# Rescheduling of the output projection: earlier second products ahead of the pool switch, and the operand sums of the last loop prepared one trip ahead

A Trainium2 kernel in Tile, reviewed for correctness before it was run.

## The reference

~~~python
import math
import jax, jax.numpy as jnp
from jax import lax
import numpy as np
D_MODEL = 2048
BATCH = 1
SEQ = 2048
DEPTH = 1
N_MIXERS = 4
N_SWA = (DEPTH + 3) // N_MIXERS
N_RWKV = (DEPTH + 2) // N_MIXERS
N_MLSTM = (DEPTH + 1) // N_MIXERS
N_FOX = DEPTH // N_MIXERS
SWA_HEAD_DIM = 64
SWA_HEADS = D_MODEL // SWA_HEAD_DIM
SWA_KV_HEADS = SWA_HEADS // 8
SWA_GROUP = SWA_HEADS // SWA_KV_HEADS
SWA_WIDTH = SWA_HEADS * SWA_HEAD_DIM
SWA_KV_WIDTH = SWA_KV_HEADS * SWA_HEAD_DIM
SWA_IN = 2 * SWA_WIDTH + 2 * SWA_KV_WIDTH
SWA_WINDOW = 128
SWA_BLOCK = 128
REL_BUCKETS = 32
REL_MAX_DIST = 128
RWKV_HEAD_DIM = 64
RWKV_HEADS = D_MODEL // RWKV_HEAD_DIM
RWKV_DECAY_LORA = 96
RWKV_AAA_LORA = 96
RWKV_N_MIX = 6
MLSTM_HEADS = 8
MLSTM_V_DIM = D_MODEL // MLSTM_HEADS
MLSTM_QK_DIM = MLSTM_V_DIM // 2
MLSTM_QK_WIDTH = MLSTM_HEADS * MLSTM_QK_DIM
MLSTM_V_WIDTH = MLSTM_HEADS * MLSTM_V_DIM
MLSTM_IN = 2 * MLSTM_QK_WIDTH + 3 * MLSTM_V_WIDTH + 2 * MLSTM_HEADS
MLSTM_CHUNK = 128
FOX_HEAD_DIM = 64
FOX_HEADS = D_MODEL // FOX_HEAD_DIM
FOX_WIDTH = FOX_HEADS * FOX_HEAD_DIM
FOX_IN = 4 * FOX_WIDTH + FOX_HEADS
FOX_BLOCK = 128
RMS_EPS = 1e-6
GN_EPS = 64e-5
kernel_name = "hybrid_interleaved_swa_rwkv7_mlstm_fox"
def rms_norm(x, g):
    xf = x.astype(jnp.float32)
    y = xf * lax.rsqrt(jnp.mean(xf * xf, axis=-1, keepdims=True) + RMS_EPS)
    return (y * g.astype(jnp.float32)).astype(x.dtype)
def t5_bucket(dist):
    max_exact = REL_BUCKETS // 2
    d_f = jnp.maximum(dist, 1).astype(jnp.float32)
    large = max_exact + (jnp.log(d_f / max_exact) / math.log(REL_MAX_DIST / max_exact)
                         * (REL_BUCKETS - max_exact)).astype(jnp.int32)
    large = jnp.minimum(large, REL_BUCKETS - 1)
    return jnp.where(dist < max_exact, dist, large)
def swa_sink_mixer(h, w_in, q_gain, k_gain, sinks, rel_table, w_out):
    bsz, seq, _ = h.shape
    L = SWA_BLOCK
    nb = seq // L
    q, k, v, gate = jnp.split(h @ w_in, [SWA_WIDTH, SWA_WIDTH + SWA_KV_WIDTH,
                                         SWA_WIDTH + 2 * SWA_KV_WIDTH], axis=-1)
    q = rms_norm(q.reshape(bsz, seq, SWA_KV_HEADS, SWA_GROUP, SWA_HEAD_DIM), q_gain)
    k = rms_norm(k.reshape(bsz, seq, SWA_KV_HEADS, SWA_HEAD_DIM), k_gain)
    v = v.reshape(bsz, seq, SWA_KV_HEADS, SWA_HEAD_DIM)
    pad = ((0, 0), (L, 0), (0, 0), (0, 0))
    k_pad = jnp.pad(k, pad)
    v_pad = jnp.pad(v, pad)
    qi = jnp.arange(L)[:, None]
    kj = jnp.arange(2 * L)[None, :]
    dist = qi + L - kj
    in_band = (dist >= 0) & (dist < SWA_WINDOW)
    bias = rel_table.astype(jnp.float32)[t5_bucket(jnp.maximum(dist, 0))]
    bias = bias.transpose(2, 0, 1).reshape(SWA_KV_HEADS, SWA_GROUP, L, 2 * L)
    sink = sinks.astype(jnp.float32).reshape(SWA_KV_HEADS, SWA_GROUP, 1, 1)
    scale = SWA_HEAD_DIM ** -0.5
    q_blocks = q.reshape(bsz, nb, L, SWA_KV_HEADS, SWA_GROUP, SWA_HEAD_DIM).transpose(1, 0, 2, 3, 4, 5)
    def one_block(args):
        j, qj = args
        start = j * L
        kb = lax.dynamic_slice_in_dim(k_pad, start, 2 * L, axis=1)
        vb = lax.dynamic_slice_in_dim(v_pad, start, 2 * L, axis=1)
        s = jnp.einsum('bqhgd,bkhd->bhgqk', qj, kb).astype(jnp.float32) * scale + bias
        valid = in_band & (start - L + kj >= 0)
        s = jnp.where(valid, s, -jnp.inf)
        m = jnp.maximum(jnp.max(s, axis=-1, keepdims=True), sink)
        p = jnp.exp(s - m)
        p = p / (jnp.sum(p, axis=-1, keepdims=True) + jnp.exp(sink - m))
        return jnp.einsum('bhgqk,bkhd->bqhgd', p.astype(vb.dtype), vb)
    o = lax.map(one_block, (jnp.arange(nb), q_blocks))
    o = o.transpose(1, 0, 2, 3, 4, 5).reshape(bsz, seq, SWA_WIDTH)
    return (o * jax.nn.silu(gate)) @ w_out
def rwkv7_mixer(h, mix, w_in, w0, w_lora1, w_lora2, a0, a_lora1, a_lora2,
                k_k, k_a, r_k, gn_w, gn_b, w_out):
    bsz, seq, d = h.shape
    H, N = RWKV_HEADS, RWKV_HEAD_DIM
    f32 = jnp.float32
    xx = jnp.pad(h, ((0, 0), (1, 0), (0, 0)))[:, :-1] - h
    xm = h[None] + xx[None] * mix[:, None, None, :]
    r, k, v, g = jnp.einsum('cbsd,cde->cbse', xm[:4], w_in)
    w_pre = (w0 + jnp.tanh(xm[4] @ w_lora1) @ w_lora2).astype(f32)
    log_w = -jnp.exp(-jax.nn.softplus(-w_pre) - 0.5)
    a = jax.nn.sigmoid((a0 + (xm[5] @ a_lora1) @ a_lora2).astype(f32))
    def heads(t):
        return t.astype(f32).reshape(bsz, seq, H, N)
    r, k, v, a, log_w = heads(r), heads(k), heads(v), heads(a), heads(log_w)
    kk = k * k_k.astype(f32).reshape(H, N)
    kk = kk / jnp.maximum(jnp.sqrt(jnp.sum(kk * kk, axis=-1, keepdims=True)), 1e-12)
    k = k * (1.0 + (a - 1.0) * k_a.astype(f32).reshape(H, N))
    def step(state, inp):
        r_t, w_t, k_t, v_t, kk_t, a_t = inp
        sa = jnp.einsum('bhvk,bhk->bhv', state, -kk_t)
        state = (state * w_t[:, :, None, :]
                 + sa[..., None] * (kk_t * a_t)[:, :, None, :]
                 + v_t[..., None] * k_t[:, :, None, :])
        return state, jnp.einsum('bhvk,bhk->bhv', state, r_t)
    def tm(t):
        return t.transpose(1, 0, 2, 3)
    state0 = jnp.zeros((bsz, H, N, N), f32)
    _, y = lax.scan(step, state0, (tm(r), tm(jnp.exp(log_w)), tm(k), tm(v), tm(kk), tm(a)))
    y = tm(y)
    mu = jnp.mean(y, axis=-1, keepdims=True)
    var = jnp.mean(jnp.square(y - mu), axis=-1, keepdims=True)
    y = ((y - mu) * lax.rsqrt(var + GN_EPS)).reshape(bsz, seq, d) * gn_w + gn_b
    bonus = jnp.sum(r * k * r_k.astype(f32), axis=-1, keepdims=True) * v
    y = y + bonus.reshape(bsz, seq, d)
    return (y.astype(h.dtype) * jax.nn.silu(g)) @ w_out
def mlstm_mixer(h, w_in, b_i, b_f, h_gain, w_out):
    bsz, seq, _ = h.shape
    H, dk, dv, L = MLSTM_HEADS, MLSTM_QK_DIM, MLSTM_V_DIM, MLSTM_CHUNK
    nc = seq // L
    f32 = jnp.float32
    s1 = MLSTM_QK_WIDTH
    s2 = s1 + MLSTM_QK_WIDTH
    s3 = s2 + MLSTM_V_WIDTH
    s4 = s3 + MLSTM_V_WIDTH
    s5 = s4 + MLSTM_V_WIDTH
    s6 = s5 + H
    q, k, v, o_pre, gate, i_pre, f_pre = jnp.split(h @ w_in, [s1, s2, s3, s4, s5, s6], axis=-1)
    q = q.astype(f32).reshape(bsz, seq, H, dk) * dk ** -0.5
    k = k.astype(f32).reshape(bsz, seq, H, dk)
    v = v.astype(f32).reshape(bsz, seq, H, dv)
    i_log = (i_pre + b_i).astype(f32)
    f_log = jax.nn.log_sigmoid((f_pre + b_f).astype(f32))
    def chunks(t):
        t = t.reshape((bsz, nc, L) + t.shape[2:])
        return jnp.moveaxis(t, (1, 3), (0, 2))
    tri = jnp.tril(jnp.ones((L, L), dtype=bool))
    def chunk_step(carry, inp):
        C, n, m = carry
        qc, kc, vc, ic, fc = inp
        b = jnp.cumsum(fc, axis=-1)
        g = b[..., -1]
        dmat = jnp.where(tri, b[..., :, None] - b[..., None, :] + ic[..., None, :], -jnp.inf)
        inter = b + m[..., None]
        m_t = jnp.maximum(inter, jnp.max(dmat, axis=-1))
        w_intra = jnp.exp(dmat - m_t[..., None])
        w_inter = jnp.exp(inter - m_t)
        sw = jnp.einsum('bhtd,bhsd->bhts', qc, kc) * w_intra
        num = (w_inter[..., None] * jnp.einsum('bhvk,bhtk->bhtv', C, qc)
               + jnp.einsum('bhts,bhsv->bhtv', sw, vc))
        den = w_inter * jnp.einsum('bhk,bhtk->bht', n, qc) + jnp.sum(sw, axis=-1)
        h_t = num / jnp.maximum(jnp.abs(den), jnp.exp(-m_t))[..., None]
        decay_s = g[..., None] - b + ic
        m_new = jnp.maximum(g + m, jnp.max(decay_s, axis=-1))
        ws = jnp.exp(decay_s - m_new[..., None])
        carry_scale = jnp.exp(g + m - m_new)
        C = carry_scale[..., None, None] * C + jnp.einsum('bhs,bhsv,bhsk->bhvk', ws, vc, kc)
        n = carry_scale[..., None] * n + jnp.einsum('bhs,bhsk->bhk', ws, kc)
        return (C, n, m_new), h_t
    carry0 = (jnp.zeros((bsz, H, dv, dk), f32), jnp.zeros((bsz, H, dk), f32), jnp.zeros((bsz, H), f32))
    _, hs = lax.scan(chunk_step, carry0, (chunks(q), chunks(k), chunks(v), chunks(i_log), chunks(f_log)))
    hs = jnp.moveaxis(hs, (0, 2), (1, 3)).reshape(bsz, seq, H, dv)
    hs = rms_norm(hs, h_gain).reshape(bsz, seq, MLSTM_V_WIDTH).astype(h.dtype)
    return (hs * jax.nn.sigmoid(o_pre) * jax.nn.silu(gate)) @ w_out
def fox_mixer(h, w_in, b_f, q_gain, k_gain, w_out):
    bsz, seq, _ = h.shape
    H, dh, L = FOX_HEADS, FOX_HEAD_DIM, FOX_BLOCK
    nb = seq // L
    W = FOX_WIDTH
    q, k, v, gate, f_pre = jnp.split(h @ w_in, [W, 2 * W, 3 * W, 4 * W], axis=-1)
    q = rms_norm(q.reshape(bsz, seq, H, dh), q_gain)
    k = rms_norm(k.reshape(bsz, seq, H, dh), k_gain)
    v = v.reshape(bsz, seq, H, dh)
    log_f = jax.nn.log_sigmoid((f_pre + b_f).astype(jnp.float32))
    F = jnp.cumsum(log_f, axis=1).transpose(0, 2, 1)
    q_blocks = q.reshape(bsz, nb, L, H, dh).transpose(1, 0, 2, 3, 4)
    F_blocks = F.reshape(bsz, H, nb, L).transpose(2, 0, 1, 3)
    key_pos = jnp.arange(seq)
    scale = dh ** -0.5
    def one_block(args):
        j, qj, Fj = args
        s = (jnp.einsum('bqhd,bkhd->bhqk', qj, k).astype(jnp.float32) * scale
             + (Fj[..., :, None] - F[:, :, None, :]))
        q_pos = j * L + jnp.arange(L)
        s = jnp.where(key_pos[None, :] <= q_pos[:, None], s, -jnp.inf)
        p = jax.nn.softmax(s, axis=-1)
        return jnp.einsum('bhqk,bkhd->bqhd', p.astype(v.dtype), v)
    o = lax.map(one_block, (jnp.arange(nb), q_blocks, F_blocks))
    o = o.transpose(1, 0, 2, 3, 4).reshape(bsz, seq, W)
    return (o * jax.nn.silu(gate)) @ w_out
def setup_inputs(seed: int = 0) -> dict:
    key = jax.random.key(seed)
    keys = jax.random.split(key, 48)
    counter = [0]
    def next_key():
        kk = keys[counter[0]]
        counter[0] += 1
        return kk
    def nrm(shape, scale):
        return jax.random.normal(next_key(), shape, jnp.float32) * scale
    def gain(shape):
        return 1.0 + nrm(shape, 0.05)
    D = D_MODEL
    return {
        "x": nrm((BATCH, SEQ, D), 1.0),
        "rel_bias": nrm((REL_BUCKETS, SWA_HEADS), 0.2),
        "swa_norm": gain((N_SWA, D)),
        "swa_w_in": nrm((N_SWA, D, SWA_IN), D ** -0.5),
        "swa_q_gain": gain((N_SWA, SWA_HEAD_DIM)),
        "swa_k_gain": gain((N_SWA, SWA_HEAD_DIM)),
        "swa_sinks": nrm((N_SWA, SWA_HEADS), 0.5),
        "swa_w_out": nrm((N_SWA, SWA_WIDTH, D), SWA_WIDTH ** -0.5),
        "rwkv_norm": gain((N_RWKV, D)),
        "rwkv_mix": jax.random.uniform(next_key(), (N_RWKV, RWKV_N_MIX, D), jnp.float32),
        "rwkv_w_in": nrm((N_RWKV, 4, D, D), D ** -0.5),
        "rwkv_w0": -2.0 + nrm((N_RWKV, D), 1.0),
        "rwkv_w_lora1": nrm((N_RWKV, D, RWKV_DECAY_LORA), D ** -0.5),
        "rwkv_w_lora2": nrm((N_RWKV, RWKV_DECAY_LORA, D), 0.5 * RWKV_DECAY_LORA ** -0.5),
        "rwkv_a0": nrm((N_RWKV, D), 0.1),
        "rwkv_a_lora1": nrm((N_RWKV, D, RWKV_AAA_LORA), D ** -0.5),
        "rwkv_a_lora2": nrm((N_RWKV, RWKV_AAA_LORA, D), 0.5 * RWKV_AAA_LORA ** -0.5),
        "rwkv_k_k": 0.85 + nrm((N_RWKV, D), 0.05),
        "rwkv_k_a": 1.0 + nrm((N_RWKV, D), 0.05),
        "rwkv_r_k": nrm((N_RWKV, RWKV_HEADS, RWKV_HEAD_DIM), 0.1),
        "rwkv_gn_w": gain((N_RWKV, D)),
        "rwkv_gn_b": nrm((N_RWKV, D), 0.02),
        "rwkv_w_out": nrm((N_RWKV, D, D), D ** -0.5),
        "mlstm_norm": gain((N_MLSTM, D)),
        "mlstm_w_in": nrm((N_MLSTM, D, MLSTM_IN), D ** -0.5),
        "mlstm_b_i": nrm((N_MLSTM, MLSTM_HEADS), 0.1),
        "mlstm_b_f": 3.0 + nrm((N_MLSTM, MLSTM_HEADS), 0.5),
        "mlstm_h_gain": gain((N_MLSTM, MLSTM_HEADS, MLSTM_V_DIM)),
        "mlstm_w_out": nrm((N_MLSTM, MLSTM_V_WIDTH, D), MLSTM_V_WIDTH ** -0.5),
        "fox_norm": gain((N_FOX, D)),
        "fox_w_in": nrm((N_FOX, D, FOX_IN), D ** -0.5),
        "fox_b_f": 3.0 + nrm((N_FOX, FOX_HEADS), 0.5),
        "fox_q_gain": gain((N_FOX, FOX_HEAD_DIM)),
        "fox_k_gain": gain((N_FOX, FOX_HEAD_DIM)),
        "fox_w_out": nrm((N_FOX, FOX_WIDTH, D), FOX_WIDTH ** -0.5),
    }
def reference(x, rel_bias, swa_norm, swa_w_in, swa_q_gain, swa_k_gain, swa_sinks, swa_w_out,
              rwkv_norm, rwkv_mix, rwkv_w_in, rwkv_w0, rwkv_w_lora1, rwkv_w_lora2, rwkv_a0,
              rwkv_a_lora1, rwkv_a_lora2, rwkv_k_k, rwkv_k_a, rwkv_r_k, rwkv_gn_w, rwkv_gn_b,
              rwkv_w_out, mlstm_norm, mlstm_w_in, mlstm_b_i, mlstm_b_f, mlstm_h_gain, mlstm_w_out,
              fox_norm, fox_w_in, fox_b_f, fox_q_gain, fox_k_gain, fox_w_out):
    for layer in range(DEPTH):
        kind, idx = layer % N_MIXERS, layer // N_MIXERS
        if kind == 0:
            x = x + swa_sink_mixer(rms_norm(x, swa_norm[idx]), swa_w_in[idx], swa_q_gain[idx],
                                   swa_k_gain[idx], swa_sinks[idx], rel_bias, swa_w_out[idx])
        elif kind == 1:
            x = x + rwkv7_mixer(rms_norm(x, rwkv_norm[idx]), rwkv_mix[idx], rwkv_w_in[idx],
                                rwkv_w0[idx], rwkv_w_lora1[idx], rwkv_w_lora2[idx], rwkv_a0[idx],
                                rwkv_a_lora1[idx], rwkv_a_lora2[idx], rwkv_k_k[idx], rwkv_k_a[idx],
                                rwkv_r_k[idx], rwkv_gn_w[idx], rwkv_gn_b[idx], rwkv_w_out[idx])
        elif kind == 2:
            x = x + mlstm_mixer(rms_norm(x, mlstm_norm[idx]), mlstm_w_in[idx], mlstm_b_i[idx],
                                mlstm_b_f[idx], mlstm_h_gain[idx], mlstm_w_out[idx])
        else:
            x = x + fox_mixer(rms_norm(x, fox_norm[idx]), fox_w_in[idx], fox_b_f[idx],
                              fox_q_gain[idx], fox_k_gain[idx], fox_w_out[idx])
    return x
_drawn_inputs = setup_inputs
def setup_inputs(seed=0):
    import zlib
    import numpy as np
    out = dict(_drawn_inputs(seed))
    spreads = {}
    factors = {'rel_bias': 3.163,
     'swa_norm': 6.167,
     'swa_q_gain': 8.0,
     'swa_k_gain': 8.0,
     'swa_sinks': 192.846}
    for name, (base, spread) in spreads.items():
        noise = np.random.default_rng([zlib.crc32(name.encode()), seed]).standard_normal(out[name].shape)
        drawn = base * np.exp(spread * noise) if base else spread * noise
        out[name] = __import__('jax').numpy.asarray(drawn.astype(out[name].dtype))
    for name, factor in factors.items():
        out[name] = (out[name] * factor).astype(out[name].dtype)
    return out
~~~

## The kernel before

This version passed the check below.

~~~python
import math
from contextlib import ExitStack
import concourse.bass as bass
import concourse.tile as tile
from concourse import bass_utils, mybir
from concourse.masks import make_identity
from concourse._compat import with_exitstack
F32 = mybir.dt.float32
F32R = mybir.dt.float32r
I8 = mybir.dt.int8
AF = mybir.ActivationFunctionType
ALU = mybir.AluOpType
AX = mybir.AxisListType
P = 128
D = 2048
S = 2048
KT = D // P
HALF = 1024
NB = HALF // P
CH = 512
HEADS = 32
DH = 64
EPS = 1e-6
RAW = 4
NEG = -1e30
@with_exitstack
def swa_layer_kernel(ctx: ExitStack, tc: tile.TileContext, xT: bass.AP, x: bass.AP, w_in: bass.AP,
                     w_out: bass.AP, g_norm: bass.AP, q_gain: bass.AP, k_gain: bass.AP,
                     sinks: bass.AP, band: bass.AP, out: bass.AP):
    nc = tc.nc
    PSUM, DRAM = bass.MemoryType.PSUM, bass.MemoryType.DRAM
    const = ctx.enter_context(tc.tile_pool(name="const", bufs=1))
    big = ctx.enter_context(tc.tile_pool(name="big", bufs=2 * KT))
    st = ctx.enter_context(tc.tile_pool(name="st", bufs=2))
    evp = ctx.enter_context(tc.tile_pool(name="evp", bufs=4))
    attention = ctx.enter_context(ExitStack())
    at = attention.enter_context(tc.tile_pool(name="at", bufs=2))
    dram = ctx.enter_context(tc.tile_pool(name="dram", bufs=1, space=DRAM))
    ps_acc = ctx.enter_context(tc.tile_pool(name="ps_acc", bufs=4, space=PSUM))
    ps_s = ctx.enter_context(tc.tile_pool(name="ps_s", bufs=1, space=PSUM))
    ps_t = ctx.enter_context(tc.tile_pool(name="ps_t", bufs=1, space=PSUM))
    ps_o = ctx.enter_context(tc.tile_pool(name="ps_o", bufs=1, space=PSUM))
    k_sp = [dram.tile([2, P, S], F32, name=f"k_sp{g}") for g in range(4)]
    v_sp = [dram.tile([S, P], F32, name=f"v_sp{g}") for g in range(4)]
    o_sp = [dram.tile([2, P, KT, P], F32, name=f"o_sp{t}") for t in range(S // P // 2)]
    r_sp = [dram.tile([NB, P], F32, name=f"r_sp{c}") for c in range(2)]
    ident = const.tile([P, P], F32, name="ident")
    make_identity(nc, ident)
    maskU = const.tile([P, P], I8, name="maskU")
    nc.gpsimd.memset(maskU, 1)
    nc.gpsimd.affine_select(out=maskU, in_=maskU, pattern=[[1, P]], compare_op=ALU.is_gt,
                            fill=0.0, base=0, channel_multiplier=-1)
    negt = const.tile([P, 1], F32, name="negt")
    nc.gpsimd.memset(negt, NEG)
    mhalf = const.tile([P, 16], F32, name="mhalf")
    nc.gpsimd.memset(mhalf, -0.5)
    gT = const.tile([P, KT], F32, name="gT")
    ones = const.tile([P, 1], F32, name="ones")
    nc.gpsimd.memset(ones, 1.0)
    msum = const.tile([P, NB, 4], F32, name="msum")
    eps_t = const.tile([P, S // P], F32, name="eps_t")
    rstd = const.tile([P, S // P], F32, name="rstd")
    zero = nc.gpsimd.to_reg(0.0)
    def load_big(c, ks=range(KT), cuts=(0, HALF), xsq=None):
        hi, lo = [], []
        for k in ks:
            raw = st.tile([P, HALF], F32, tag="raw", name="raw", bufs=RAW)
            h = big.tile([P, HALF], F32R, tag="big", name="bigh")
            l = big.tile([P, HALF], F32R, tag="big", name="bigl")
            for a, b in zip(cuts, cuts[1:]):
                nc.sync.dma_start(out=raw[:, a:b], in_=xT[k * P:(k + 1) * P, c * HALF + a:c * HALF + b])
                nc.scalar.activation(out=h[:, a:b], in_=raw[:, a:b], func=AF.Copy, scale=gT[:, k:k + 1])
                nc.vector.scalar_tensor_tensor(out=l[:, a:b], in0=raw[:, a:b], scalar=gT[:, k:k + 1],
                                               in1=h[:, a:b].bitcast(F32), op0=ALU.mult, op1=ALU.subtract)
                if xsq:
                    square_sums(k, raw, a, b, xsq)
            hi.append(h)
            lo.append(l)
        return hi, lo
    def load_stat(src, qs=range(2), cuts=(0, HALF), between=None):
        parts = []
        for q in qs:
            raw = st.tile([P, HALF], F32, tag="raw", name="raw", bufs=RAW)
            for a, b in zip(cuts, cuts[1:]):
                nc.sync.dma_start(out=raw[:, a:b].rearrange("p (k c) -> p k c", c=P),
                                  in_=src[:, q * 8 + a // P:q * 8 + b // P, :])
                if between and a == 0:
                    between()
            parts += split_stat(raw, cuts)
        return parts
    def split_stat(raw, cuts=(0, HALF)):
        parts = []
        for n in range(2):
            h = st.tile([P, CH], F32R, tag="wh", name="wh", bufs=3)
            l = st.tile([P, CH], F32R, tag="wl", name="wl", bufs=3)
            for a, b in zip(cuts, cuts[1:]):
                a, b = max(a - n * CH, 0), min(b - n * CH, CH)
                if a < b:
                    r = raw[:, n * CH + a:n * CH + b]
                    nc.scalar.copy(out=h[:, a:b], in_=r)
                    nc.vector.tensor_tensor(out=l[:, a:b], in0=r, in1=h[:, a:b].bitcast(F32), op=ALU.subtract)
            parts.append((h, l))
        return parts
    def new_acc():
        return [ps_acc.tile([P, CH], F32, tag="acc", name="acc") for _ in range(2)]
    def gemm(stat, res, acc=None, ks=range(KT)):
        if acc is None:
            acc = new_acc()
        for k in ks:
            h, l = stat[k // 4]
            cs = slice((k % 4) * P, (k % 4 + 1) * P)
            for n in range(2):
                nc.tensor.matmul(acc[n], h[:, cs], res[0][k][:, n * CH:(n + 1) * CH],
                                 start=(k == 0), stop=False)
            for n in range(2):
                nc.tensor.matmul(acc[n], h[:, cs], res[1][k][:, n * CH:(n + 1) * CH],
                                 start=False, stop=False)
            for n in range(2):
                nc.tensor.matmul(acc[n], l[:, cs], res[0][k][:, n * CH:(n + 1) * CH],
                                 start=False, stop=(k == KT - 1))
        return acc
    def square_sums(k, raw, a, b, xsq):
        for i in range(a, b, CH):
            cs = slice(i, i + CH)
            if k == 0:
                nc.scalar.activation(out=xsq[i // CH], in_=raw[:, cs], func=AF.Square)
            else:
                sq = evp.tile([P, CH], F32, tag="ev", name="xq")
                nc.scalar.activation(out=sq, in_=raw[:, cs], func=AF.Square)
                nc.gpsimd.tensor_tensor(out=xsq[i // CH], in0=xsq[i // CH], in1=sq, op=ALU.add)
    def block_sums(b):
        for i in range(4):
            xs = evp.tile([P, CH], F32, tag="ev", name="xb")
            nc.sync.dma_start(out=xs, in_=x[b * P:(b + 1) * P, i * CH:(i + 1) * CH])
            nc.scalar.activation(out=xs, in_=xs, func=AF.Square, accum_out=msum[:, b % NB, i:i + 1])
    def stats(c, xsq=None):
        bs = slice(c * NB, (c + 1) * NB)
        ms = at.tile([P, NB], F32, tag="ms", name="ms")
        if xsq:
            ss = ps_t.tile([P, NB], F32, tag="t", name="xss")
            for b in range(NB):
                nc.tensor.matmul(ss[:, b:b + 1], xsq[b // 4][:, b % 4 * P:(b % 4 + 1) * P], ones, start=True, stop=True)
        else:
            ss = at.tile([P, NB], F32, tag="xss", name="xss", bufs=1)
            nc.vector.tensor_reduce(out=ss, in_=msum, op=ALU.add, axis=AX.X)
        nc.vector.tensor_scalar(out=ms, in0=ss, scalar1=1.0 / D, scalar2=EPS, op0=ALU.mult, op1=ALU.add)
        nc.vector.tensor_scalar(out=eps_t[:, bs], in0=ms, scalar1=EPS, scalar2=None, op0=ALU.mult)
        nc.gpsimd.tensor_tensor(out=rstd[:, bs], in0=ms, in1=mhalf[:, 0:NB], op=ALU.pow)
        tp = ps_o.tile([P, CH], F32, tag="o", name="tp")
        nc.tensor.transpose(out=tp[0:NB, 0:P], in_=rstd[:, bs], identity=ident)
        rr = at.tile([P, CH], F32, tag="lg", name="rr")
        nc.vector.tensor_copy(out=rr[0:NB, 0:P], in_=tp[0:NB, 0:P])
        nc.sync.dma_start(out=r_sp[c][:, :], in_=rr[0:NB, 0:P])
    def load_rb(c):
        rb = const.tile([P, HALF], F32, tag="rb", name=f"rb{c}")
        nc.sync.dma_start(out=rb, in_=r_sp[c].rearrange("b p -> (b p)").partition_broadcast(P))
        return rb
    def evac_q(acc, c):
        part = at.tile([P, 32], F32, tag="part", name="part", bufs=1)
        par2 = at.tile([P, 32], F32, tag="par2", name="par2", bufs=1)
        qs = []
        for n in range(2):
            a = acc[n]
            qq = at.tile([P, 2, CH], F32R, tag="qq", name="qq", bufs=3)
            for h in range(2):
                hs, ls = slice(h * DH, (h + 1) * DH), slice((1 - h) * DH, (2 - h) * DH)
                nc.scalar.copy(out=qq[hs, h], in_=a[hs])
                nc.vector.tensor_tensor(out=qq[ls, h], in0=a[hs], in1=qq[hs, h].bitcast(F32), op=ALU.subtract)
            qs.append(qq)
            sq = evp.tile([P, CH], F32, tag="ev", name="sq")
            nc.scalar.activation(out=sq, in_=a, func=AF.Square)
            sqt = evp.tile([P, CH], F32, tag="ev", name="sqt")
            nc.vector.transpose(out=sqt, in_=sq)
            nc.vector.tensor_reduce(out=part[:, n * 16:(n + 1) * 16], in_=sqt.rearrange("p (j f) -> p j f", f=32),
                                    op=ALU.add, axis=AX.X)
        aq = at.tile([P, 2, NB], F32, tag="aq", name="aq", bufs=1)
        for h in range(2):
            r = slice(h * DH, h * DH + 32)
            nc.vector.tensor_copy(out=par2[r], in_=part[h * DH + 32:(h + 1) * DH])
            for j in range(4):
                nc.vector.tensor_tensor(out=aq[j * 32:(j + 1) * 32, h], in0=part[r].rearrange("p (b j) -> p b j", j=4)[:, :, j],
                                        in1=par2[r].rearrange("p (b j) -> p b j", j=4)[:, :, j], op=ALU.add)
        nc.vector.scalar_tensor_tensor(
            out=aq, in0=aq, scalar=1.0 / DH, in1=eps_t[:, c * NB:(c + 1) * NB].unsqueeze(1).broadcast_to([P, 2, NB]),
            op0=ALU.mult, op1=ALU.add)
        rq = at.tile([P, 2, NB], F32, tag="rq", name="rq", bufs=3)
        nc.gpsimd.tensor_tensor(out=rq.rearrange("p h b -> p (h b)"), in0=aq.rearrange("p h b -> p (h b)"),
                                in1=mhalf, op=ALU.pow)
        return qs, rq
    def transposed(acc, tiles):
        late = any(acc is a for a in accs)
        ts = []
        for n in range(2):
            pool, tag = ((ps_t, "t"), (ps_o, "o"))[n]
            ts.append(pool.tile([P, CH], F32, tag=tag, name="tr") if late else acc[n])
        for t, src in zip(ts, tiles):
            for j in range(4):
                nc.tensor.transpose(out=t[:, j * P:(j + 1) * P], in_=src[:, j * P:(j + 1) * P], identity=ident)
        return ts
    def copy_out(acc):
        cs = [evp.tile([P, CH], F32, tag="ev", name="kv") for _ in range(2)]
        for n in range(2):
            nc.scalar.copy(out=cs[n], in_=acc[n])
        return cs
    def evac_k(acc, c, pair, kcs):
        ts = transposed(acc, kcs)
        ak = at.tile([P, NB, 2], F32, tag="ak", name="ak", bufs=1)
        for n, t in enumerate(ts):
            sq = evp.tile([P, CH], F32, tag="ev", name="ksq")
            nc.scalar.activation(out=sq, in_=t, func=AF.Square)
            nc.vector.tensor_reduce(out=ak[:, n * 4:(n + 1) * 4].rearrange("p b g -> p (b g)"),
                                    in_=sq.rearrange("p (a d) -> p a d", d=DH), op=ALU.add, axis=AX.X)
        nc.vector.scalar_tensor_tensor(
            out=ak, in0=ak, scalar=1.0 / DH, in1=eps_t[:, c * NB:(c + 1) * NB].unsqueeze(2).broadcast_to([P, NB, 2]),
            op0=ALU.mult, op1=ALU.add)
        rk = at.tile([P, 2 * NB], F32, tag="rk", name="rk", bufs=1)
        nc.gpsimd.tensor_tensor(out=rk, in0=ak.rearrange("p b g -> p (b g)"), in1=mhalf, op=ALU.pow)
        kns = [evp.tile([P, CH], F32, tag="ev", name="kn") for _ in ts]
        for n, (t, kn) in enumerate(zip(ts, kns)):
            nc.vector.tensor_tensor(out=kn.rearrange("p (a d) -> p a d", d=DH), in0=t.rearrange("p (a d) -> p a d", d=DH),
                                    in1=rk[:, n * 8:(n + 1) * 8].unsqueeze(2).broadcast_to([P, 8, DH]), op=ALU.mult)
        ts = transposed(acc, kns)
        for n, t in enumerate(ts):
            kh = evp.tile([P, CH], F32R, tag="ev", name="kh")
            nc.scalar.activation(out=kh, in_=t, func=AF.Copy, scale=gk)
            kl = evp.tile([P, CH], F32R, tag="ev", name="kl")
            nc.vector.scalar_tensor_tensor(out=kl, in0=t, scalar=gk, in1=kh.bitcast(F32), op0=ALU.mult, op1=ALU.subtract)
            cs = slice(c * HALF + n * CH, c * HALF + (n + 1) * CH)
            for g in range(2):
                gs = slice(g * DH, (g + 1) * DH)
                for i, src in enumerate((kh, kl)):
                    for r in range(2):
                        nc.sync.dma_start(out=k_sp[2 * pair + g][i, r * DH:(r + 1) * DH, cs], in_=src[gs].bitcast(F32))
    def evac_v(acc, c, pair, vcs):
        for n, t in enumerate(transposed(acc, vcs)):
            for m in range(2):
                vt = evp.tile([P, 2, 2, 2, DH], F32R, tag="ev", name="vhl")
                for j in range(2):
                    b = c * NB + n * 4 + m * 2 + j
                    tj = t[:, (m * 2 + j) * P:(m * 2 + j + 1) * P].rearrange("p (g d) -> p g d", d=DH)
                    nc.scalar.activation(out=vt[:, j, :, 0, :], in_=tj, func=AF.Copy, scale=rstd[:, b:b + 1])
                    nc.vector.scalar_tensor_tensor(out=vt[:, j, :, 1, :], in0=tj, scalar=rstd[:, b:b + 1],
                                                   in1=vt[:, j, :, 0, :].bitcast(F32), op0=ALU.mult, op1=ALU.subtract)
                t0 = c * HALF + n * CH + m * 2 * P
                for g in range(2):
                    nc.sync.dma_start(
                        out=v_sp[2 * pair + g][t0:t0 + 2 * P, :].rearrange("(j p) e -> p j e", p=P),
                        in_=vt[:, :, g].bitcast(F32).rearrange("p j s d -> p j (s d)"))
    def evac_g(acc, rb):
        gs = []
        for n in range(2):
            cs = slice(n * CH, (n + 1) * CH)
            h = evp.tile([P, CH], F32, tag="ev", name="gh")
            nc.vector.scalar_tensor_tensor(out=h, in0=acc[n], scalar=0.5, in1=rb[:, cs], op0=ALU.mult, op1=ALU.mult)
            gt = at.tile([P, CH], F32, tag="gt", name="gt", bufs=3)
            nc.scalar.activation(out=gt, in_=h, func=AF.Tanh)
            nc.vector.scalar_tensor_tensor(out=gt, in0=gt, scalar=1.0, in1=h, op0=ALU.add, op1=ALU.mult)
            gs.append(gt)
        return gs
    def load_bias(cb):
        bt = at.tile([P, 2, P], F32, tag="bias", name="bias")
        nc.sync.dma_start(out=bt, in_=band[cb])
        return bt
    def load_kv(g, c, n):
        kk = at.tile([P, 2, 5 * P], F32R, tag="kk", name="kk")
        vv = at.tile([P, 5, P], F32R, tag="vv", name="vv")
        j = c * NB + n * 4
        lo = 0 if j else 1
        ts = slice((j - 1 + lo) * P, (j + 4) * P)
        nc.sync.dma_start(out=kk[:, :, lo * P:].bitcast(F32), in_=k_sp[g][:, :, ts].rearrange("i p t -> p i t"))
        nc.sync.dma_start(out=vv[:, lo:].bitcast(F32), in_=v_sp[g][ts, :].rearrange("(b p) e -> p b e", p=P))
        return kk, vv
    def unit(cb, j, qq, rq, gt, kk, vv, bt):
        i0 = j % 4
        hs = slice(2 * cb, 2 * cb + 2)
        first = j == 0
        s = ps_s.tile([P, 2, 2, 2 * P], F32, tag="s", name="s")
        for b in range(2):
            lo = P if first and b == 0 else 0
            for h in range(2):
                for i in range(2):
                    nc.tensor.matmul(s[:, b, h, lo:], qq[:, h, (i0 + b) * P:(i0 + b + 1) * P],
                                     kk[:, i, (i0 + b) * P + lo:(i0 + b + 2) * P], start=(i == 0), stop=(i == 1))
        if first:
            mask = maskU.unsqueeze(1).broadcast_to([P, 2, P])
            nc.vector.copy_predicated(out=s[:, 0, :, P:], mask=mask, data=negt.unsqueeze(2).broadcast_to([P, 2, P]))
            nc.vector.copy_predicated(out=s[:, 1, :, P:], mask=mask, data=s[:, 1, :, 0:P])
        else:
            sf = s.rearrange("p b h k -> p (b h) k")
            nc.vector.copy_predicated(out=sf[:, :, P:], mask=maskU.unsqueeze(1).broadcast_to([P, 4, P]), data=sf[:, :, 0:P])
        lg = at.tile([P, 2, 2, P], F32, tag="lg", name="lg")
        for b in range(2):
            for h in range(2):
                r = rq[:, h, j % NB + b:j % NB + b + 1]
                nc.vector.scalar_tensor_tensor(out=lg[:, b, h], in0=s[:, b, h, P:], scalar=r, in1=bt[:, h, :],
                                               op0=ALU.mult, op1=ALU.add)
        lf = lg.rearrange("p b h k -> p (b h) k")
        mx = at.tile([P, 2, 2], F32, tag="mx", name="mx")
        nc.vector.tensor_reduce(out=mx.rearrange("p b h -> p (b h)"), in_=lf, op=ALU.max, axis=AX.X)
        nm = at.tile([P, 2, 2], F32, tag="nm", name="nm")
        nc.vector.scalar_tensor_tensor(out=nm, in0=mx, scalar=-1.0, in1=nsink[:, hs].unsqueeze(1).broadcast_to([P, 2, 2]),
                                       op0=ALU.mult, op1=ALU.min)
        es = at.tile([P, 2, 2], F32, tag="es", name="es")
        nc.vector.tensor_tensor(out=es, in0=nm, in1=sink[:, hs].unsqueeze(1).broadcast_to([P, 2, 2]), op=ALU.add)
        den = at.tile([P, 2, 2], F32, tag="den", name="den")
        for b in range(2):
            for h in range(2):
                nc.scalar.activation(out=lg[:, b, h], in_=lg[:, b, h], func=AF.Exp, bias=nm[:, b, h:h + 1],
                                     accum_out=den[:, b, h:h + 1])
        nc.scalar.activation(out=es, in_=es, func=AF.Exp)
        nc.vector.tensor_tensor(out=den, in0=den, in1=es, op=ALU.add)
        nc.vector.reciprocal(out=den, in_=den)
        nc.vector.tensor_tensor(out=lf, in0=lf, in1=den.rearrange("p b h -> p (b h)").unsqueeze(2).broadcast_to([P, 4, P]),
                                op=ALU.mult)
        t = ps_t.tile([P, 4, P], F32, tag="t", name="pt")
        for i in range(4):
            nc.tensor.transpose(out=t[:, i, :], in_=lf[:, i, :], identity=ident)
        ph = at.tile([P, 4, P], F32R, tag="ph", name="ph", bufs=1)
        nc.scalar.copy(out=ph, in_=t)
        pl = at.tile([P, 4, P], F32R, tag="pl", name="pl", bufs=1)
        nc.vector.tensor_tensor(out=pl, in0=t, in1=ph.bitcast(F32), op=ALU.subtract)
        cur, prev = [], []
        for n, src in (("php", ph), ("plp", pl)):
            dst = at.tile([P, 4, P], F32R, tag=n, name=n, bufs=1)
            nc.gpsimd.affine_select(out=dst, in_=src.bitcast(F32), pattern=[[0, 4], [-1, P]], compare_op=ALU.is_gt,
                                    fill=zero, base=0, channel_multiplier=1)
            nc.gpsimd.affine_select(out=src, in_=src.bitcast(F32), pattern=[[0, 4], [1, P]], compare_op=ALU.is_ge,
                                    fill=zero, base=0, channel_multiplier=-1)
            prev.append(dst)
            cur.append(src)
        o = ps_o.tile([P, 4, P], F32, tag="o", name="o")
        for b in range(2):
            terms = [] if first and b == 0 else [(vv[:, i0 + b, :], p) for p in prev]
            terms += [(vv[:, i0 + b + 1, :], p) for p in cur]
            for i, (v, p) in enumerate(terms):
                nc.tensor.matmul(o[:, 2 * b:2 * b + 2, :], v, p[:, 2 * b:2 * b + 2, :],
                                 start=(i == 0), stop=(i == len(terms) - 1))
        bot = at.tile([DH, 4, P], F32, tag="bot", name="bot", bufs=1)
        nc.scalar.copy(out=bot, in_=o[DH:P])
        og = at.tile([P, 2, P], F32, tag="og", name="og", bufs=1)
        for h in range(2):
            nc.vector.tensor_tensor(out=og[h * DH:(h + 1) * DH], in0=o[0:DH, h::2, :], in1=bot[:, h::2, :], op=ALU.add)
        nc.vector.tensor_tensor(out=og, in0=og, in1=gt[:, i0 * P:(i0 + 2) * P].rearrange("p (b q) -> p b q", b=2), op=ALU.mult)
        nc.sync.dma_start(out=o_sp[j // 2][:, :, cb, :].rearrange("b p q -> p b q"), in_=og)
    steps = []
    for c in range(2):
        for pair in range(2):
            steps += [("k", c, pair), ("v", c, pair)]
            for i in range(8):
                steps += [("g", c, pair * 8 + i), ("q", c, pair * 8 + i)]
    def stat_src(step):
        kind, c, i = step
        return w_in[{"q": 0, "k": 16, "v": 18, "g": 20}[kind] + i]
    units = {}
    for n, (kind, c, i) in enumerate(steps):
        if kind == "q":
            for b in range(0, NB, 2):
                units.setdefault(n + 1 + b // 4, []).append((i, c * NB + b))
    def evacuate(step, acc, copies=None):
        kind, c, i = step
        if kind == "q":
            queries[i, c] = evac_q(acc, c)
        elif kind == "k":
            with tc.high_priority(offset=400):
                evac_k(acc, c, i, copies or copy_out(acc))
        elif kind == "v":
            evac_v(acc, c, i, copies or copy_out(acc))
        else:
            gates[i, c] = evac_g(acc, rb)
    queries, gates, bias, kv = {}, {}, {}, {}
    def beside(n):
        for cb, j in units.get(n, []):
            c, half = j // NB, j % NB // 4
            if (cb, c) not in bias:
                bias[cb, c] = load_bias(cb)
            if (cb // 4, c, half) not in kv:
                kv[cb // 4, c, half] = load_kv(cb // 4, c, half)
            qs, rq = queries[cb, c]
            unit(cb, j, qs[half], rq, gates[cb, c][half], *kv[cb // 4, c, half], bias[cb, c])
    s0, s1 = stat_src(steps[0]), stat_src(steps[1])
    st0, st1, res = [], [], ([], [])
    accs = [new_acc() for _ in range(2)]
    xsq = [at.tile([P, CH], F32, tag="bias", name="xsq") for _ in range(2)]
    def load_x(k):
        if k == 0:
            nc.sync.dma_start(out=gT, in_=g_norm)
        h, l = load_big(0, [k], (0, HALF) if k else (0, CH, HALF), xsq)
        res[0].extend(h)
        res[1].extend(l)
    for q in range(2):
        st0 += load_stat(s0, [q]) if q else load_stat(s0, [q], (0, P, HALF), lambda: load_x(0))
        for k in range(q * 8, q * 8 + 8):
            if k:
                load_x(k)
            if k % 8 == 0:
                st1 += load_stat(s1, [q])
            gemm(st0, res, accs[0], [k])
            gemm(st1, res, accs[1], [k])
    stat = load_stat(stat_src(steps[2]))
    gk = const.tile([P, 1], F32, name="gk")
    gk2 = const.tile([P, 1], F32, name="gk2")
    for h in range(2):
        nc.sync.dma_start(out=gk[h * DH:(h + 1) * DH], in_=q_gain)
        nc.sync.dma_start(out=gk2[h * DH:(h + 1) * DH], in_=k_gain)
    nc.vector.scalar_tensor_tensor(out=gk, in0=gk, scalar=DH ** -0.5, in1=gk2, op0=ALU.mult, op1=ALU.mult)
    sink = const.tile([P, HEADS], F32, name="sink")
    nc.sync.dma_start(out=sink, in_=sinks.partition_broadcast(P))
    nsink = const.tile([P, HEADS], F32, name="nsink")
    nc.vector.tensor_scalar(out=nsink, in0=sink, scalar1=-1.0, scalar2=None, op0=ALU.mult)
    stats(0, xsq)
    rb = load_rb(0)
    copies = [copy_out(a) for a in accs]
    evacuate(steps[0], accs[0], copies[0])
    evacuate(steps[1], accs[1], copies[1])
    for n, step in enumerate(steps):
        if n < 2:
            continue
        nxt = load_stat(stat_src(steps[n + 1])) if n + 1 < len(steps) else None
        if 4 <= n < 4 + NB:
            block_sums(NB + n - 4)
        elif n == 4 + NB:
            stats(1)
        beside(n)
        acc = gemm(stat, res)
        if n + 1 < len(steps) and steps[n + 1][1] != step[1]:
            with tc.high_priority(offset=300):
                res = load_big(1)
        evacuate(step, acc)
        if n == 35:
            rb = load_rb(1)
        stat = nxt
    M8 = 8
    gp = None
    def big_pair(src):
        h = big.tile([P, 2, CH], F32R, tag="big", name="wbh")
        l = big.tile([P, 2, CH], F32R, tag="big", name="wbl")
        nc.scalar.copy(out=h, in_=src)
        nc.vector.tensor_tensor(out=l, in0=src, in1=h.bitcast(F32), op=ALU.subtract)
        return [(h[:, j], l[:, j]) for j in range(2)]
    def quarter(c, kh, nh, kk):
        raw = st.tile([P, 2, CH], F32, tag="raw", name="wraw", bufs=RAW)
        r0, c0 = (kh * 8 + 2 * kk) * P, c * HALF + nh * CH
        nc.sync.dma_start(out=raw, in_=w_out[r0:r0 + 2 * P, c0:c0 + CH].rearrange("(j p) n -> p j n", p=P))
        return raw
    def vec(out, a, b, op):
        nc.vector.tensor_tensor(out=out, in0=a, in1=b, op=op)
    def pool(out, a, b, op):
        nc.gpsimd.tensor_tensor(out=out, in0=a, in1=b, op=op)
    def prep_b(c, ops, kh):
        for kk in range(4):
            ops["b11" if kh == 0 else "b21"] += big_pair(quarter(c, kh, 0, kk))
    def prep_early(c, ops, kk):
        b12, b22, b11 = quarter(c, 0, 1, kk), quarter(c, 1, 1, kk), quarter(c, 0, 0, kk)
        vec(b12, b22, b12, ALU.subtract)
        vec(b12, b12, b11, ALU.add)
        ops["t2"] += big_pair(b12)
        b21 = quarter(c, 1, 0, kk)
        vec(b21, b12, b21, ALU.subtract)
        ops["t4"] += big_pair(b21)
    def prep_late(c, ops, kk):
        b22, b12 = quarter(c, 1, 1, kk), quarter(c, 0, 1, kk)
        ops["b22"] += big_pair(b22)
        vec(b22, b22, b12, ALU.subtract)
        ops["t3"] += big_pair(b22)
        b11 = quarter(c, 0, 0, kk)
        vec(b11, b12, b11, ALU.subtract)
        ops["t1"] += big_pair(b11)
    def load_o(t, kh, own=True):
        if gp is None or not own:
            raw = st.tile([P, HALF], F32, tag="raw", name="oraw", bufs=RAW)
        else:
            raw = gp.tile([P, HALF], F32, tag="oraw", name="oraw", bufs=4)
        nc.sync.dma_start(out=raw.rearrange("p (k c) -> p k c", c=P), in_=o_sp[t // 2][t % 2][:, kh * 8:(kh + 1) * 8, :])
        return raw
    def product(parts, operand):
        acc = ps_acc.tile([P, CH], F32, tag="acc", name="acc")
        for k in range(8):
            h, l = parts[k // 4]
            cs = slice((k % 4) * P, (k % 4 + 1) * P)
            bh, bl = operand[k]
            nc.tensor.matmul(acc, h[:, cs], bh, start=(k == 0), stop=False)
            nc.tensor.matmul(acc, h[:, cs], bl, start=False, stop=False)
            nc.tensor.matmul(acc, l[:, cs], bh, start=False, stop=(k == 7))
        return acc
    def rows(ap, t, c, nh):
        return ap[t * P:(t + 1) * P, c * HALF + nh * CH:c * HALF + (nh + 1) * CH]
    def load_xs(t, c, nh, tag="xo", bufs=6):
        xs = gp.tile([P, CH], F32, tag=tag, name=tag, bufs=bufs)
        nc.sync.dma_start(out=xs, in_=rows(x, t, c, nh))
        return xs
    NAMES = ("b11", "b21", "t2", "t4", "t3", "t1", "b22")
    operands = {c: {n: [] for n in NAMES} for c in range(2)}
    with tc.high_priority(offset=300):
        for kh in range(2):
            prep_b(0, operands[0], kh)
    for c in range(2):
        ops, x1, v4 = operands[c], {}, {}
        def first(i):
            acc = product(split_stat(load_o(i, 0)), ops["b11"])
            x1[i] = evp.tile([P, CH], F32, tag="ev", name="x1") if i < 4 else gp.tile([P, CH], F32, tag="x1", name="x1", bufs=4)
            nc.scalar.copy(out=x1[i], in_=acc)
        def second(i):
            acc = product(split_stat(load_o(i, 1)), ops["b21"])
            xs = load_xs(i, c, 0)
            pool(xs, xs, x1[i], ALU.add)
            vec(xs, acc, xs, ALU.add)
            nc.sync.dma_start(out=rows(out, i, c, 0), in_=xs)
        if c == 0:
            for n in range(2):
                beside(len(steps) + n)
                first(2 * n)
                first(2 * n + 1)
            attention.close()
            gp = ctx.enter_context(tc.tile_pool(name="gp", bufs=1, reuse_waits="tile"))
            for i in range(4):
                second(i)
        for i in range(4 if c == 0 else 0, M8):
            first(i)
            second(i)
            if i >= 4:
                prep_early(c, ops, i - 4)
        for i in range(M8):
            acc = product(split_stat(load_o(i + 8, 1)), ops["t4"])
            v4[i] = load_xs(i + 8, c, 0, "v4", 8)
            vec(v4[i], v4[i], acc, ALU.subtract)
            if i >= 4:
                prep_late(c, ops, i - 4)
        for i in range(M8):
            a11, a21, a22, a12 = [load_o(t, kh, i % 2 == 0) for t, kh in ((i, 0), (i + 8, 0), (i + 8, 1), (i, 1))]
            pool(a11, a11, a21, ALU.subtract)
            vec(a21, a21, a22, ALU.add)
            pool(a22, a22, a11, ALU.subtract)
            vec(a12, a12, a22, ALU.subtract)
            u = x1[i]
            acc = product(split_stat(a22), ops["t2"])
            vec(u, acc, u, ALU.add)
            acc = product(split_stat(a11), ops["t3"])
            u3 = gp.tile([P, CH], F32, tag="xo", name="u3", bufs=6)
            vec(u3, acc, u, ALU.add)
            pool(v4[i], v4[i], u3, ALU.add)
            nc.sync.dma_start(out=rows(out, i + 8, c, 0), in_=v4[i])
            x22, x12 = load_xs(i + 8, c, 1), load_xs(i, c, 1)
            pool(u3, u3, x22, ALU.add)
            pool(x12, x12, u, ALU.add)
            if i == M8 - 1 and c == 0:
                with tc.high_priority(offset=100):
                    for kh in range(2):
                        prep_b(1, operands[1], kh)
            acc = product(split_stat(a21), ops["t1"])
            vec(u3, acc, u3, ALU.add)
            nc.sync.dma_start(out=rows(out, i + 8, c, 1), in_=u3)
            vec(x12, acc, x12, ALU.add)
            acc = product(split_stat(a12), ops["b22"])
            vec(x12, acc, x12, ALU.add)
            nc.sync.dma_start(out=rows(out, i, c, 1), in_=x12)
def kernel(**inputs):
    import numpy as np
    import concourse.bacc as bacc
    from concourse.bass_utils import run_bass_kernel_spmd as run
    x = np.ascontiguousarray(np.asarray(inputs["x"])[0])
    dist = (np.arange(P)[:, None] - np.arange(P)[None, :]) % P
    far = 16 + (np.log(np.maximum(dist, 1).astype(np.float32) / 16) / math.log(8) * 16).astype(np.int32)
    bucket = np.where(dist < 16, dist, np.minimum(far, 31))
    arrays = {
        "xT": np.ascontiguousarray(x.T),
        "x": x,
        "w_in": np.ascontiguousarray(np.asarray(inputs["swa_w_in"])[0].reshape(KT, P, 36, P).transpose(2, 1, 0, 3)),
        "w_out": np.ascontiguousarray(np.asarray(inputs["swa_w_out"])[0]),
        "g_norm": np.ascontiguousarray(np.asarray(inputs["swa_norm"])[0].reshape(KT, P).T),
        "q_gain": np.ascontiguousarray(np.asarray(inputs["swa_q_gain"])[0].reshape(DH, 1)),
        "k_gain": np.ascontiguousarray(np.asarray(inputs["swa_k_gain"])[0].reshape(DH, 1)),
        "sinks": np.ascontiguousarray(np.asarray(inputs["swa_sinks"])[0]),
        "band": np.ascontiguousarray(np.asarray(inputs["rel_bias"])[bucket].reshape(P, P, 16, 2).transpose(2, 0, 3, 1)),
    }
    nc = bacc.Bacc("TRN2", target_bir_lowering=False, num_devices=1, dynamic_dma_scratch_size=1024)
    args = [nc.dram_tensor(n, a.shape, mybir.dt.from_np(a.dtype), kind="ExternalInput").ap() for n, a in arrays.items()]
    out = nc.dram_tensor("out", (S, D), F32, kind="ExternalOutput").ap()
    with tile.TileContext(nc, schedule_with_timeline_sim=True) as tc:
        swa_layer_kernel(tc, *args, out)
    r = run(nc, [arrays], core_ids=[0])
    return r.results[0]["out"].reshape(1, S, D)
~~~

## The change

The change aims to keep TensorE fed in the w_out phase. The four early `second(i)` calls move in front of `attention.close()`, with their residual tiles taken from the `raw` tag, so they need not wait for the `gp` pool. The loads and elementwise sums of a11, a21, a22 and a12 become `sums(i)`, issued one trip ahead of the products that use them, with `sums(0)` issued inside the t4 loop. `prep_late` also starts one trip earlier, so its operands are ready sooner.

~~~diff
--- before.py
+++ after.py
@@ -500,38 +500,52 @@
             x1[i] = evp.tile([P, CH], F32, tag="ev", name="x1") if i < 4 else gp.tile([P, CH], F32, tag="x1", name="x1", bufs=4)
             nc.scalar.copy(out=x1[i], in_=acc)
         def second(i):
             acc = product(split_stat(load_o(i, 1)), ops["b21"])
-            xs = load_xs(i, c, 0)
+            if gp is None:
+                xs = st.tile([P, CH], F32, tag="raw", name="xo", bufs=RAW)
+                nc.sync.dma_start(out=xs, in_=rows(x, i, c, 0))
+            else:
+                xs = load_xs(i, c, 0)
             pool(xs, xs, x1[i], ALU.add)
             vec(xs, acc, xs, ALU.add)
             nc.sync.dma_start(out=rows(out, i, c, 0), in_=xs)
         if c == 0:
-            for n in range(2):
-                beside(len(steps) + n)
-                first(2 * n)
-                first(2 * n + 1)
+            beside(len(steps))
+            first(0)
+            first(1)
+            beside(len(steps) + 1)
+            first(2)
+            first(3)
+            for i in range(4):
+                second(i)
             attention.close()
             gp = ctx.enter_context(tc.tile_pool(name="gp", bufs=1, reuse_waits="tile"))
-            for i in range(4):
-                second(i)
         for i in range(4 if c == 0 else 0, M8):
             first(i)
             second(i)
             if i >= 4:
                 prep_early(c, ops, i - 4)
-        for i in range(M8):
-            acc = product(split_stat(load_o(i + 8, 1)), ops["t4"])
-            v4[i] = load_xs(i + 8, c, 0, "v4", 8)
-            vec(v4[i], v4[i], acc, ALU.subtract)
-            if i >= 4:
-                prep_late(c, ops, i - 4)
-        for i in range(M8):
+        ss = {}
+        def sums(i):
             a11, a21, a22, a12 = [load_o(t, kh, i % 2 == 0) for t, kh in ((i, 0), (i + 8, 0), (i + 8, 1), (i, 1))]
             pool(a11, a11, a21, ALU.subtract)
             vec(a21, a21, a22, ALU.add)
             pool(a22, a22, a11, ALU.subtract)
             vec(a12, a12, a22, ALU.subtract)
+            ss[i] = a11, a21, a22, a12
+        for i in range(M8):
+            acc = product(split_stat(load_o(i + 8, 1)), ops["t4"])
+            v4[i] = load_xs(i + 8, c, 0, "v4", 8)
+            vec(v4[i], v4[i], acc, ALU.subtract)
+            if 3 <= i < 7:
+                prep_late(c, ops, i - 3)
+            if i == 6:
+                sums(0)
+        for i in range(M8):
+            if i + 1 < M8:
+                sums(i + 1)
+            a11, a21, a22, a12 = ss.pop(i)
             u = x1[i]
             acc = product(split_stat(a22), ops["t2"])
             vec(u, acc, u, ALU.add)
             acc = product(split_stat(a11), ops["t3"])
~~~

## The check

The check is the build for the chip, then a run in the instruction-level simulator with its race detector on. The run must end, and the outputs must be finite and agree with the reference within bounds. The ways it can end:

A. it passes
B. a data race: two accesses to the same memory (SBUF, PSUM or DRAM) that nothing orders, a PSUM bank conflict among them
C. a semaphore race: a wait that different increments can meet, or an increment or clear that is not ordered with a wait and can change what the wait sees
D. deadlock or hang: instructions wait on each other for ever, whether the build finds the cycle, the simulator stops, or the run times out
E. NaN or inf turns up in an output or on the way
F. wrong values: finite, but they differ from the reference by more than the check allows
G. a read of memory that was never written or still holds another tile's data, or an access out of bounds
H. the build refuses the kernel: no space, an operand or instruction that the hardware rules do not allow, or a check of the builder such as low-precision accumulation
I. the chip stops the program with an error

## The review, before the run

**Early `second(i)`, `gp is None`.** Each trip takes two `raw` slots of four, one for `load_o` and one for `xs`. The load is free after `split_stat`, and `xs` is free after its store to `out`. The product needs only the load, which comes first in code order, so the slots drain. `[P, CH]` fits in a slot sized for `[P, HALF]`. The tile dependencies order `pool(xs, xs, x1[i])`, `vec(xs, acc, xs)` and the store. Safe.

**x1 in `evp`.** `x1[0..3]` fill the four `ev` slots, and nothing else asks for `ev` before the last loop of c=0 reads them. Unchanged and safe.

**o_sp reads.** `first(0..3)` and `second(0..3)` read blocks 0 to 3, written by units with c=0. DRAM tile tracking orders them. Safe.

**`attention.close()` moved later.** No `at` tile is used after it. `gp` opens over the released space as before, with `reuse_waits="tile"`. Safe.

**`big` slots (32).** In the t4 loop, t2 and t4 hold 16. `prep_late` asks for 6 per call, 24 in all. The 16 slots freed by b11 and b21 cover kk=0, kk=1 and two of the three pairs of kk=2. The rest must wait for the last t4 product, at i=7. That also held before the change. It works only if trip 7 can run without them.

**Alternation in `sums`.** `load_o(t, kh, i % 2 == 0)` puts even trips in `gp` tag `oraw` (bufs=4) and odd trips in `st` tag `raw` (4). Each `sums` therefore fills its whole tag. In the last loop, `sums(i + 1)` uses the other tag from trip i, so the pair fits. `sums(i + 2)` then waits for trip i's `split_stat` calls, which come earlier in the code. At i=7 of c=0, `prep_b(1)` comes after the splits of a22 and a11, so two `raw` slots can be freed. Safe.

**`sums(0)` inside the t4 loop: the place that deserves the least trust.**
- `if i == 6: sums(0)` allocates four `oraw` tiles, which is every slot of that tag.
- The next trip, i=7, runs `product(split_stat(load_o(i + 8, 1)), ops["t4"])`. `load_o` defaults to `own=True` and `gp` is set, so this is a fifth `oraw` tile.
- None of the four is released early. The tiles a11, a21, a22 and a12 are updated in place and kept in `ss[0]`. Their last reads are `split_stat(a22)`, `split_stat(a11)`, `split_stat(a21)` and `split_stat(a12)` in trip 0 of the last loop.
- Those calls write new `wh` and `wl` tiles. Tiles of one tag are first written in code order, so trip 7's `wh` pair must be written before a22's.
- Trip 7's `wh` pair needs the load of block 15, and that load needs an `oraw` slot.

The cycle is: load of block 15 → an `oraw` slot → `split_stat` of some `ss[0]` tile → its `wh` tile, behind trip 7's `wh` tile → load of block 15. Reordering other ready work cannot break it, because both edges are slot order within a tag. The blocked t4 product also keeps eight `big` slots, so `prep_late(2)` and `prep_late(3)` cannot finish either.

Before the change, `sums` work for trip 0 came after all eight t4 loads. Each of those loads was released by its own split, so the fifth request never arose. The cycle appears at c=0, and the slot scheduler should find it during the build.

**Numerics.** The Strassen-like combinations, signs and operand names are unchanged. Values would agree if it ran.

**Races, PSUM.** `acc` tiles are still one bank each from `ps_acc`, and no new PSUM use appears.

Chances: A 7%, B 1%, C 1%, D 87%, E 0%, F 1%, G 1%, H 2%, I 0%.
Forecast: D.

## The result

The version deadlocked.

~~~text
DeadlockException: Deadlock detected!
Tile v4_22022 (needed by I-22023, InstDMACopy from kernel.py::489) is waiting for a slot of tag 'v4' (without tag= or offset=, a tile's tag is its name) of pool 'gp' (bufs=8); all of that tag's slots are held by v4_19618, v4_19656, v4_19694, v4_19732, v4_19790, v4_19848, v4_19906, v4_19976.
Tile wbh_19867 (needed by I-19869, InstTensorCopy from kernel.py::437) is waiting for a slot of tag 'big' of pool 'big' (bufs=32); all of that tag's slots are held by wbh_19284, wbh_19291, wbh_19380, wbh_19387, wbh_19476, wbh_19483, wbh_19572, wbh_19579, wbh_19739, wbh_19744, wbh_19751, wbh_19797, wbh_19802, wbh_19809, wbh_19855, wbh_19860, wbl_19285, wbl_19292, wbl_19381, wbl_19388, wbl_19477, wbl_19484, wbl_19573, wbl_19580, wbl_19740, wbl_19745, wbl_19752, wbl_19798, wbl_19803, wbl_19810, wbl_19856, wbl_19861.
Tile oraw_19979 (needed by I-19980, InstDMACopy from kernel.py::473) is waiting for a slot of tag 'raw' of pool 'st' (bufs=4); all of that tag's slots are held by wraw_19864, wraw_19909, wraw_19911, wraw_19922.
Tile oraw_19941 (needed by I-19942, InstDMACopy from kernel.py::473) is waiting for a slot of tag 'oraw' (without tag= or offset=, a tile's tag is its name) of pool 'gp' (bufs=4); all of that tag's slots are held by oraw_19929, oraw_19931, oraw_19933, oraw_19935.
If the tiles on a line above must be live at the same time, raise bufs= for their tag or give some of them another tag.
  line 592, in kernel: with tile.TileContext(nc, schedule_with_timeline_sim=True) as tc:
~~~

## The repair

A later version passed the same check. Against the failing version:

~~~diff
--- before.py
+++ after.py
@@ -446,9 +446,9 @@
         nc.vector.tensor_tensor(out=out, in0=a, in1=b, op=op)
     def pool(out, a, b, op):
         nc.gpsimd.tensor_tensor(out=out, in0=a, in1=b, op=op)
-    def prep_b(c, ops, kh):
+    def prep_b(c, ops, name, kh, nh):
         for kk in range(4):
-            ops["b11" if kh == 0 else "b21"] += big_pair(quarter(c, kh, 0, kk))
+            ops[name] += big_pair(quarter(c, kh, nh, kk))
     def prep_early(c, ops, kk):
         b12, b22, b11 = quarter(c, 0, 1, kk), quarter(c, 1, 1, kk), quarter(c, 0, 0, kk)
         vec(b12, b22, b12, ALU.subtract)
@@ -459,7 +459,6 @@
         ops["t4"] += big_pair(b21)
     def prep_late(c, ops, kk):
         b22, b12 = quarter(c, 1, 1, kk), quarter(c, 0, 1, kk)
-        ops["b22"] += big_pair(b22)
         vec(b22, b22, b12, ALU.subtract)
         ops["t3"] += big_pair(b22)
         b11 = quarter(c, 0, 0, kk)
@@ -491,8 +490,8 @@
     NAMES = ("b11", "b21", "t2", "t4", "t3", "t1", "b22")
     operands = {c: {n: [] for n in NAMES} for c in range(2)}
     with tc.high_priority(offset=300):
-        for kh in range(2):
-            prep_b(0, operands[0], kh)
+        prep_b(0, operands[0], "b11", 0, 0)
+        prep_b(0, operands[0], "b21", 1, 0)
     for c in range(2):
         ops, x1, v4 = operands[c], {}, {}
         def first(i):
@@ -533,14 +532,18 @@
             pool(a22, a22, a11, ALU.subtract)
             vec(a12, a12, a22, ALU.subtract)
             ss[i] = a11, a21, a22, a12
+        raw = load_o(8, 1)
         for i in range(M8):
-            acc = product(split_stat(load_o(i + 8, 1)), ops["t4"])
+            parts = split_stat(raw)
+            if i + 1 < M8:
+                raw = load_o(i + 9, 1)
+            if i >= 6:
+                prep_b(c, ops, "b22", 1, 1) if i == 7 else sums(0)
+            acc = product(parts, ops["t4"])
             v4[i] = load_xs(i + 8, c, 0, "v4", 8)
             vec(v4[i], v4[i], acc, ALU.subtract)
-            if 3 <= i < 7:
-                prep_late(c, ops, i - 3)
-            if i == 6:
-                sums(0)
+            if 2 <= i < 6:
+                prep_late(c, ops, i - 2)
         for i in range(M8):
             if i + 1 < M8:
                 sums(i + 1)
@@ -558,8 +561,8 @@
             pool(x12, x12, u, ALU.add)
             if i == M8 - 1 and c == 0:
                 with tc.high_priority(offset=100):
-                    for kh in range(2):
-                        prep_b(1, operands[1], kh)
+                    prep_b(1, operands[1], "b11", 0, 0)
+                    prep_b(1, operands[1], "b21", 1, 0)
             acc = product(split_stat(a21), ops["t1"])
             vec(u3, acc, u3, ALU.add)
             nc.sync.dma_start(out=rows(out, i + 8, c, 1), in_=u3)
~~~

## Which parts matter

Each of these was run through the same check:

- only the part of the repair at lines 462 to 462 (from `ops["b22"] += big_pair(b22)`) of the failing version: was refused by the build ("IndexError: list index out of range /   line 592, in kernel: swa_layer_kernel(tc, *args, out) /   line 566, in swa_layer_kernel: acc = product(split_stat(a12), ops["b22"])")
- the repair without its part at lines 462 to 462 (from `ops["b22"] += big_pair(b22)`) of the failing version: deadlocked ("DeadlockException: Deadlock detected! / Tile wbh_19953 (needed by I-19955, InstTensorCopy from kernel.py::437) is waiting for a slot of tag 'big' of pool 'big' (bufs=32); all of that tag's slots are held by wbh_19284, wbh_19380, wbh_19476, wbh_19572, wbh_19703, wbh_19708, wbh_19715, wbh_19761, wbh_19766, wbh_19773, wbh_19819, wbh_19824, wbh_19831, wbh_19877, wbh_19882, wbh_19889, wbl_19285, wbl_19381, wbl_19477, wbl_19573, wbl_19704, wbl_19709, wbl_19716, wbl_19762, wbl_19767, wbl_19774, wbl_19820, wbl_19825, wbl_19832, wbl_19878, wbl_19883, wbl_19890. /")
- the repair without its part at lines 536 to 543 (from `for i in range(M8):`) of the failing version: was refused by the build ("IndexError: list index out of range /   line 592, in kernel: swa_layer_kernel(tc, *args, out) /   line 566, in swa_layer_kernel: acc = product(split_stat(a12), ops["b22"])")

## Why

**The cause.** Three lines of the t4 loop make it together: `acc = product(split_stat(load_o(i + 8, 1)), ops["t4"])`, `if i == 6:` and `sums(0)`. With `gp` open, `load_o` defaults to the `gp` tag `oraw`, which has `bufs=4`. `sums(0)` also uses that tag, because `i % 2 == 0`, and takes four tiles.

**Placing the tiles.** There are eight v4 tiles per `c`. The eight holders `v4_19618` to `v4_19976` are therefore trips 0 to 7 of c=0, and `v4_22022` is trip 0 of c=1. Between `v4_19906` (trip 6) and `v4_19976` (trip 7) stand first `oraw_19929`, `oraw_19931`, `oraw_19933` and `oraw_19935`, then `oraw_19941`. The four are `sums(0)`. The fifth is trip 7's load of block 15.

**The cycle.**
- The holders come first in code order, and block 15 waits for one of their slots.
- Each holder is kept in `ss[0]` and last read by a `split_stat` in trip 0 of the last loop.
- That call first-writes a `wh` tile, which must come after trip 7's `wh` tile of the same tag.
- Trip 7's `wh` tile reads block 15, so nothing can move.

The tool prints the slot wait. The `wh` order edge follows from the code and is not printed.

**The other lines of the message follow from this.**
- The `big` holders are 16 tiles of t2 and t4, 12 of `prep_late(0)` and `prep_late(1)`, and 4 of `prep_late(2)`. `wbh_19867` is the t1 pair of `prep_late(2)`. It waits for t4 tiles, which are freed only after trip 7's product.
- `wraw_19864` (`prep_late(2)`) and three `wraw` tiles of `prep_late(3)` hold `raw` while they wait for `big`.
- `oraw_19979`, the first tile of `sums(1)`, waits behind them.
- `v4_22022` waits for the last loop of c=0.

**What the repair does.** The t4 loop now loads one trip ahead. In trip 6, `raw = load_o(i + 9, 1)` stands before `sums(0)`, so block 15 asks for its slot first. Some `sums(0)` tile may still wait for block 15, but block 15 is released by trip 7's `split_stat`, which precedes every split of `ss[0]`. By this reading block 15 no longer waits for any tile of `sums(0)`, and the cycle is gone. The whole repair passed, and no buffer was enlarged.

The repair also moves b22 out of `prep_late` into `prep_b(c, ops, "b22", 1, 1)` at trip 7. `prep_late` then needs 16 `big` tiles, exactly those freed by b11 and b21, and only b22's 8 wait for t4. The new `prep_b` signature and its call sites serve this move. The earlier `second(i)` calls and their `raw` residual tiles stay in the passing version, so they are not the fault.

**What the part runs settle.** Dropping line 462 alone leaves b22 empty, hence the IndexError. Leaving out lines 536 to 543 does the same. Both stop before any slot is scheduled.

The repair without line 462 prepares b22 twice. It holds 8 (t2) + 24 (`prep_late`) = 32 `big` tiles, all the slots there are, and the first pair of `prep_b` finds none. The t4 tiles are no longer among its holders, so the products of the t4 loop had been scheduled. This is a different deadlock, made by the partial repair.

**What stays open.** No run changes the load order and leaves the preparation of b22 wholly as it was, so it is not shown that the load order alone suffices. A smaller candidate is to leave the rest as it is and call `sums(0)` at `i == 7`, after trip 7's load (not run).

## On a chip

The build stopped in slot scheduling, so no program existed to run on a chip. The waits form a real cycle in the code, and the Trainium skill's "Debugging Trainium Hangs" names an unsatisfiable set of dependencies as a usual cause of kernel hangs; that a program with these waits would hang is an inference that no run shows.

## The review in hindsight

The review was right, and the deciding step was counting the `oraw` requests in code order: four from `sums(0)` at the end of trip 6, then a fifth from trip 7's `load_o`. It then asked when the four are released, found the `split_stat` calls of the last loop, and saw that their `wh` tiles stand behind trip 7's. The tool's `oraw` line names exactly that waiter and those holders. Its `big` count, with two of the three pairs of `prep_late(2)` placed, also matches the message.

There is one real gap. On the alternation it says "`sums(i + 1)` uses the other tag from trip i, so the pair fits". That leaves out that the `raw` tag is shared with the `quarter` tiles of `prep_late`. In the message `oraw_19979` of `sums(1)` waits behind four such `wraw` tiles. That wait is a consequence here and not part of the cycle, but the tag was not empty as the sentence assumes.

## What to carry to other kernels

When a load is moved one trip ahead, list every request for its tag in the new code order and count the slots. If the prefetched tiles fill the tag and another request for that tag comes before their last read, look for a path from their release back to that request. Follow first-write order in other tags as well: here the edge that closed the cycle was the order of `wh` tiles, and the message does not print it. In a long deadlock message, find the wait that explains the others before enlarging any buffer.
